# A change to a kernel

A Trainium2 kernel in raw Bass. Each change is traced through the code before it is run; then its result is given, and at the end why.

## The inputs

From the reference program:

~~~python
D_MODEL = 2048
BATCH = 1
SEQ = 256
DEPTH = 2
PLE_DIM = 256
EPS = 1e-6
RW_HEAD_DIM = 64
RW_WIDTH = D_MODEL // 4
RW_HEADS = RW_WIDTH // RW_HEAD_DIM
RW_DECAY_RANK = 32
RW_AAA_RANK = 32
RW_GATE_RANK = 96
RW_LN_EPS = 64e-5
RW_COLS = 3 * RW_WIDTH + RW_DECAY_RANK + RW_AAA_RANK + RW_GATE_RANK
GD_HEAD_DIM = 128
GD_WIDTH = 3 * D_MODEL // 8
GD_HEADS = GD_WIDTH // GD_HEAD_DIM
GD_CONV = 5
GD_CHUNK = 64
GD_COLS = 4 * GD_WIDTH + 4 * GD_HEADS
ML_V_DIM = 128
ML_QK_DIM = 64
ML_WIDTH = D_MODEL - RW_WIDTH - GD_WIDTH
ML_HEADS = ML_WIDTH // ML_V_DIM
ML_CHUNK = 64
ML_GATE_CAP = 15.0
ML_COLS = 2 * ML_HEADS * ML_QK_DIM + 2 * ML_WIDTH + 4 * ML_HEADS
N_IN = RW_COLS + GD_COLS + ML_COLS
D_FF = 11 * D_MODEL // 4
FFN_CONV = 3
kernel_name = "hybrid_rwkv7_gdn_mlstm_encoder"
~~~

The reference program's inputs, by name, type and shape:

~~~text
x: float32 [1, 256, 2048]
p: float32 [2, 1, 256, 256]
norm_mix: float32 [2, 2048]
w_in: float32 [2, 2048, 7120]
rw_shift_mu: float32 [2, 2, 1696]
rw_w0: float32 [2, 2, 512]
rw_w2: float32 [2, 2, 32, 512]
rw_a0: float32 [2, 2, 512]
rw_a2: float32 [2, 2, 32, 512]
rw_g2: float32 [2, 96, 512]
rw_k_k: float32 [2, 512]
rw_k_a: float32 [2, 512]
rw_r_k: float32 [2, 8, 64]
rw_ln_g: float32 [2, 512]
rw_ln_b: float32 [2, 512]
gd_conv_w: float32 [2, 5, 2304]
gd_a_log: float32 [2, 2, 6]
gd_dt_bias: float32 [2, 2, 6]
gd_norm_g: float32 [2, 128]
ml_i_bias: float32 [2, 2, 6]
ml_f_bias: float32 [2, 2, 6]
ml_norm_g: float32 [2, 768]
w_out: float32 [2, 2048, 2048]
norm_ffn: float32 [2, 2048]
w_up: float32 [2, 2048, 11264]
ffn_conv_w: float32 [2, 3, 11264]
ffn_conv_b: float32 [2, 11264]
w_down: float32 [2, 5632, 2048]
norm_ple: float32 [2, 2048]
w_ple_gate: float32 [2, 2048, 2048]
w_ple_proj: float32 [2, 256, 2048]
norm_final: float32 [2048]
~~~

## The kernel

This version passes the check below. Parts that the changes do not touch are left out, as marked.

~~~python
from contextlib import ExitStack
import math
import concourse.bass as bass
from concourse import mybir
from concourse.bass import ds
F32 = mybir.dt.float32
F32R = mybir.dt.float32r
BF16 = mybir.dt.bfloat16
I16 = mybir.dt.int16
ALU = mybir.AluOpType
ACT = mybir.ActivationFunctionType
AX_X = mybir.AxisListType.X
P = 128
# ... lines 14 to 17 left out
def trunk(nc, x, p, norm_mix, w_in, rw_shift_mu, rw_w0, rw_w2, rw_a0, rw_a2, rw_g2, rw_k_k, rw_k_a,
# ... lines 19 to 21 left out
    DEPTH, D, N_IN = w_in.shape
    T = x.shape[1]
    NT = T // P
    KT = D // P
# ... lines 26 to 32 left out
    GP, MP = GH // 2, MH // 2
    TAPS, FTAPS = gd_conv_w.shape[1], ffn_conv_w.shape[1]
    FF = w_down.shape[1]
    FT = FF // P
    PLE = p.shape[3]
    assert NT == 2 and GP == MP and rw_a2.shape[2] == RD and 2 * RD <= 64 and GH % 2 == 0 and MH % 2 == 0
    RING, KS = 4, 2
    KSLOTS = KT // KS
# ... lines 41 to 53 left out
    MIXED, BY_CHANNEL = ("rw", "lora", "gdq"), ("rw", "lora", "gdq", "mlq")
# ... lines 55 to 60 left out
    NO = D // 512
    NU = FT // 4
    SL_IN = 0
    SL_OUT = SL_IN + KSLOTS * NB
    SL_UP = SL_OUT + KSLOTS * NO
    SL_DOWN = SL_UP + 2 * KSLOTS * NU
    SL_PLE = SL_DOWN + NO * FT // KS
    SL = SL_PLE + KSLOTS * NO
    AHEAD = RING - 1
    TURN_SLOT = 3
    OUT_SLOTS = 2 * NO
# ... lines 72 to 78 left out
    rows, NR = {}, 0
# ... lines 80 to 82 left out
        rows[name] = NR
        NR += n
    PT = -(-NR // P)
    with ExitStack() as ctx:
        def mono(ap, k=None):
            return ap.rearrange("p a c -> p (a c)")
# ... lines 89 to 98 left out
        H = sb("H", [P, NT, D])
# ... lines 100 to 105 left out
        uhi, ulo = upair[:, :, 0, :], upair[:, :, 1, :]
# ... lines 107 to 125 left out
        small = sb("small", [P, 16])
# ... lines 127 to 148 left out
        TN = [sb(f"TN{d}", [P, 4, P]) for d in range(2)]
        TT = [sb(f"TT{d}", [P, 4, P]) for d in range(2)]
        XS = [sb(f"XS{d}", [P, 4, P]) for d in range(2)]
# ... lines 152 to 198 left out
        pT = XS[0][:, :, :].rearrange("p a c -> p (a c)").rearrange("p (k t) -> p k t", t=T)
        ps = [ctx.enter_context(nc.psum_tensor(f"ps{i}", [P, 512], F32)) for i in range(8)]
# ... lines 201 to 213 left out
        S = {n: sem(n) for n in NAMES}
# ... lines 215 to 268 left out
        def third(ap, k):
            return ap.rearrange("p (k c) -> p k c", k=k)
# ... lines 271 to 279 left out
        def _(sp):
            for t in range(NT):
                sp.dma_start(H[:, t, :], x[0, t * P:(t + 1) * P, :]).then_inc(S["h_in"], 16)
# ... lines 283 to 298 left out
            with sp.Fori(0, DEPTH) as L:
                base = sp.snap(L * SL)
                gated = sp.snap(L * NU + (NU + 1))
                for i, b in enumerate(blocks):
                    if i == 1:
# ... lines 304 to 306 left out
                        sp.wait_ge(S["ut_ready"], L * 24 + 8)
# ... lines 308 to 325 left out
                sp.wait_ge(S["ut_ready"], L * 24 + 16)
# ... lines 327 to 344 left out
            sp.wait_ge(S["ut_ready"], DEPTH * 24)
# ... lines 346 to 353 left out
        def _(pool):
# ... lines 355 to 393 left out
            with pool.Fori(0, DEPTH) as L:
                base = pool.snap(L * SL)
# ... lines 396 to 449 left out
                pool.wait_ge(S["slot_done"], base + (RING + SL_IN + KSLOTS * (NB - 1) + 2))
# ... lines 451 to 463 left out
                def split_lo(at_slot, slot):
                    pool.wait_ge(S["lo_ready"], at_slot + (RING + slot))
                    pool.wait_ge(S["hi_ready"], at_slot + (slot + 1))
                    pool.tensor_tensor(wlo[:, slot % RING, :, :], ring[:, slot % RING, :, :],
                                       whi[:, slot % RING, :, :].bitcast(F32), ALU.subtract).then_inc(S["lo_ready"], 1)
# ... lines 469 to 521 left out
        def _(pe):
# ... lines 523 to 528 left out
            def mm(o_, a, b, start, stop):
                return pe.matmul(o_, a, b, start=start, stop=stop, skip_group_check=True)
            def turn(o_, a):
                n = a.shape[0]
                return pe.transpose(o_, a, ident[0:n, 0:n])
            def slot_wait(base, slot):
                pe.wait_ge(S["lo_ready"], base + (RING + slot + 1))
# ... lines 536 to 545 left out
            def token_product(hi, lo, slot0, base, kt, bank_of, before=None, after=None, at_slot=None):
                for i in range(NO):
                    if before:
                        before(i)
                    for k in range(kt // KS):
                        slot = slot0 + kt // KS * i + k
                        if at_slot:
                            at_slot(i, k)
                        slot_wait(base, slot)
                        for t in range(NT):
                            for kk in range(KS):
                                c = KS * k + kk
                                last = product(ps[bank_of(i, t)][:, :], (hi[:, c, t * P:(t + 1) * P], lo[:, c, t * P:(t + 1) * P]),
                                               wparts(slot, kk, 0, 512), c == 0, c == kt - 1)
                        last.then_inc(S["slot_done"], 1)
                    if after:
                        after(i)
            def rw_norms(c, n, banks=(1, 5)):
                pe.wait_ge(S["rw_sq"], n + 1)
                mm(ps[banks[0]][:, 0:T], headones[:], ch[:, 2, :], True, True).then_inc(S["rw_ssq"], 1)
# ... lines 566 to 591 left out
            def invert(m2, nt, between=None, inside=None):
# ... lines 593 to 595 left out
                for lv in range(LEV):
                    for d in range(2):
# ... lines 598 to 606 left out
                        for j in range(4):
                            if lv < LEV - 1:
                                last = mm(ps[4 * d][:, j * P:(j + 1) * P], nt(d, j), TN[d][:, j, :], True, True)
                            else:
                                last = mm(ps[4 * d][:, 64 * j:64 * j + 64], nt(d, j)[E, :], TN[d][E, j, E], True, True)
                        last.then_inc(S["inv_x"], 1)
                    for d in range(2):
# ... lines 614 to 621 left out
                        if lv == LEV - 2:
                            for j in range(4):
                                last = mm(ps[4 * d][E, 64 * j:64 * j + 64], TT[d][:, j, E], XS[d][:, j, E], True, True)
                            last.then_inc(S["inv_q"], 1)
                        for j in range(4):
                            if lv < LEV - 1:
                                last = mm(ps[4 * d + 2][:, j * P:(j + 1) * P], XS[d][:, j, :], TT[d][:, j, :], True, True)
                            else:
                                last = mm(ps[4 * d + 2][:, 64 * j:64 * j + 64], XS[d][F, j, :], TT[d][F, j, F], True, True)
                        last.then_inc(S["inv_t"], 1)
                    if between and lv in between:
                        between[lv]()
            def inverted(m2, d):
                if d:
# ... lines 636 to 658 stand in the diff
                        for d in range(2):
                            last = mm(ps[banks[j]][:, d * T:(d + 1) * T], w2sb[RD * j:RD * (j + 1), d, c * P:(c + 1) * P],
                                      zlora[RD * j:RD * (j + 1), 0, :], True, True)
                    last.then_inc(S["lora_psum"], 1)
# ... lines 663 to 684 left out
                        last.then_inc(S["gate_psum"], 1)
                for i, (kind, b, c0, tiles) in enumerate(blocks):
                    if i >= 2:
                        pe.wait_ge(S["blk_evac"], nb + (i - 1))
# ... lines 689 to 707 stand in the diff
                            for kk in range(KS):
                                u = KS * k + kk
                                hi, lo = wparts(slot, kk, off, P)
                                mm(ps[g + c][:, :], hi, upair[:, u, :, :], u == 0, False)
                                last = mm(ps[g + c][:, 0:T], lo, uhi[:, u, :], False, u == KT - 1)
                        for t in range(0 if tiles else NT):
                            w = width((kind, b, c0, tiles))
                            for kk in range(KS):
                                u = KS * k + kk
                                last = product(ps[g + t][:, 0:w], (uhi[:, u, t * P:(t + 1) * P], ulo[:, u, t * P:(t + 1) * P]),
                                               wparts(slot, kk, 0, w), u == 0, u == KT - 1)
# ... lines 719 to 729 left out
                def rw_pair(c, more):
# ... lines 731 to 747 left out
                    def keys_turned():
                        for d in range(2):
                            pe.wait_ge(S["rw_scc"], n8 + (d + 5))
                            F = FIRST[d]
                            for j in range(2):
                                last = turn(ps[4 * d + 3][:, T + j * P:T + (j + 1) * P], KB[d][:, j, F * P:(F + 1) * P])
# ... lines 754 to 890 left out
                def out_slot(g, s, banks=OUT_BANKS):
# ... lines 892 to 897 left out
                    slot_wait(base, slot)
# ... lines 899 to 904 left out
                for i in range(GP):
# ... lines 906 to 946 left out
                    for h in range(2):
                        for t in range(NT):
                            last = turn(ps[3][:, (2 * h + t) * P:(2 * h + t + 1) * P], AR[h][:, t, 0, :])
# ... lines 950 to 958 left out
                    for d in range(2):
# ... lines 960 to 962 left out
                        for h in range(2):
                            last = mm(ps[4 * d][:, h * P:(h + 1) * P], TT[d][:, 2 * h + F, :], TN[d][:, 2 * h + F, :], True, True)
                        last.then_inc(S["gd_u"], 1)
                    pe.wait_ge(S["ml_numc"], n2 + 2)
                    for d in range(2):
                        F = FIRST[d]
                        pe.wait_ge(S["gd_uf"], n2 + (d + 1))
                        for h in range(2):
                            last = mm(ps[4 * d + 2][:, h * P:(h + 1) * P], XS[d][:, h, :], ufg[d][:, h, :], True, True)
# ... lines 972 to 996 left out
                    for s in range(6, OUT_SLOTS):
                        out_slot(i, s)
                turn_out(GP)
# ... lines 1000 to 1006 stand in the diff
                    if opening and g:
                        pe.wait_ge(S["rep_ready"], L * 2 + 2)
# ... lines 1009 to 1015 stand in the diff
                            turn_scales(L * 3 + 2, 7)
                        slot_wait(la, slot)
                        for c in range(4):
                            for kk in range(KS):
# ... lines 1020 to 1022 left out
                                last = mm(ps[4 * g + c][:, 0:T], lo, uhi[:, u, :], False, u == KT - 1)
                        last.then_inc(S["slot_done"], 1)
                for g in range(2):
                    up_block(pe.snap(L * NU), base, g, opening=True)
                with pe.Fori(1, NU) as i:
                    n = pe.snap(L * NU + i)
                    la = pe.snap(base + i * (2 * KSLOTS))
                    for g in range(2):
                        up_block(n, la, g)
                pe.wait_ge(S["up_gsum"], L * NU + (NU + 1))
                def between_slots(i, k):
                    if i == 2 and k == 0:
                        pe.wait_ge(S["up_vsum"], L * NU + (NU + 1))
# ... lines 1036 to 1050 stand in the diff
                            for t in range(NT):
                                last = turn(ps[7][:, (2 * kk + t) * P:(2 * kk + t + 1) * P], pin[:, t, kk * P:(kk + 1) * P])
                        last.then_inc(S["p_turned"], 1)
                def before(i):
# ... lines 1055 to 1071 stand in the diff
            def a(o_, i_, f, **kw):
                return act.activation(o_, i_, f, **kw)
            def squares(n, i, junk):
                act.drain()
                act.wait_ge(S["h_chunk"], n + (i + 1))
                for t in range(NT):
                    k = NO * t + i
                    if t:
                        act.drain()
                    a(junk, H[:, t, 512 * i:512 * i + 512], ACT.Square, accum_out=ssum[:, k:k + 1])
            def rms(q):
                for t in range(NT):
                    act.drain()
                    a(small[:, 12:12 + NO], ssum[:, NO * t:NO * (t + 1)], ACT.Copy, accum_out=small[:, t:t + 1])
                act.drain()
                return a(small[:, 2:2 + NT], small[:, 0:NT], ACT.Sqrt, scale=1.0 / D, bias=epsb[:, 0:1])\
                    .then_inc(S["rms_ready"], 1)
            def rsqrt(o_, i_, scale, bias):
                a(o_, i_, ACT.Ln, scale=scale, bias=bias)
                act.drain()
                return a(o_, o_, ACT.Exp, scale=-0.5)
            def rw_keys(c):
                kc = rows["k_k"] + c
                a(ch[:, 1, :], zrw[:, c + RC, :], ACT.Copy, scale=par[:, kc:kc + 1])
                act.drain()
                a(ch[:, 2, :], ch[:, 1, :], ACT.Square).then_inc(S["rw_sq"], 1)
            def rw_factors(c):
                for d in range(2):
                    last = a(ch[:, 5 - 5 * d, :], swa[c][:, 1, d, :], ACT.Identity,
                      scale=par[:, rows["k_a"] + c:rows["k_a"] + c + 1], bias=k_a1[:, c:c + 1])
                return last
            def rw_norms(c, n, logs, exps, banks=(1, 5)):
                if logs:
                    act.wait_ge(S["rw_ssq"], n + 1)
                    a(ch[:, 3, :], ps[banks[0]][:, 0:T], ACT.Ln, bias=epsb[:, 0:1])
                    if c > 1:
                        act.wait_ge(S["rw_var"], n - 1)
                        a(st[:, 2, :], st[:, 1, :], ACT.Ln, scale=1.0 / 64, bias=epsb[:, 1:2])
                if exps:
                    act.drain()
                    a(ch[:, 3, :], ch[:, 3, :], ACT.Exp, scale=-0.5)
                    if c > 1:
                        a(st[:, 2, :], st[:, 2, :], ACT.Exp, scale=-0.5).then_inc(S["rw_rstd"], 1)
                    rc = rows["r_k"] + c
                    a(ch[:, 2, :], zrw[:, c, :], ACT.Copy, scale=par[:, rc:rc + 1])
                    act.drain().then_inc(S["rw_rn"], 1)
                    act.wait_ge(S["rw_vt"], n + 1)
                    for j, turned in enumerate((Vr, Vm)):
                        last = a(mono(turned[c % 2], 2), ps[banks[1]][:, j * T:(j + 1) * T], ACT.Copy)
                    last.then_inc(S["rw_vtc"], 1)
            def rw_decays(c, n2, d):
                act.wait_ge(S["rw_cs"], n2 + (d + 1))
                for t in range(NT):
                    a(ew[d][:, 1, t * P:(t + 1) * P], up_to[d][:, t, :], ACT.Exp, scale=KAPPA, bias=mid[d][:, 5 + t:6 + t])
                act.drain()
                for t in range(NT):
                    a(sums[d][:, t, :], sums[d][:, t, :], ACT.Exp, scale=-KAPPA, bias=mid[d][:, t:t + 1])
                a(mid[d][:, 3 + c % 2:4 + c % 2], mid[d][:, 2:3], ACT.Exp, scale=-1.0)
                act.drain()
                a(third(ew[d][:, 2, :], 2), ahead_of[d], ACT.Copy, scale=-1.0).then_inc(S["rw_exp"], 1)
            def t1(m2, between=None):
                ml = act.snap(m2 * LEV)
                ms = act.snap(m2 * SMALL)
                for lv in range(LEV):
                    if lv == LEV - 2:
                        for d in range(2):
                            act.wait_ge(S["inv_q"], m2 + (d + 1))
                            a(TN[d][EARLY[d], :, EARLY[d]], ps[4 * d][EARLY[d], 0:2 * P].rearrange("p (j c) -> p j c", j=4), ACT.Copy)\
                                .then_inc(S["inv_tq"], 1)
                    for d in range(2):
# ... lines 1142 to 1147 left out
                        if lv < LEV - 1:
                            a(mono(TT[d][:, :, :], 4), ps[4 * d + 2][:, :], ACT.Copy).then_inc(S[f"inv_tt{d}"], 1)
# ... lines 1150 to 1153 left out
                        between(lv)
            def split_hi(base, landed, first, end):
                for slot in range(first, end):
                    w = slot_width(slot)
# ... lines 1158 to 1168 stand in the diff
                            k = 4 * g + c
                            last = a(uhi[:, k, t * P:(t + 1) * P], bank[:, c, :], ACT.Copy, scale=par[:, row + k:row + k + 1])
# ... lines 1171 to 1182 stand in the diff
                        return
                    if kind in MIXED:
                        act.wait_ge(S["blk_taps"], L * count_to(NB, MIXED) + count_to(i, MIXED))
                    else:
                        act.wait_ge(S["blk_evac"], L * NB + (i + 1))
                    if kind == "lora":
                        a(zlora[0:RD, 0, :], zlora[0:RD, 0, :], ACT.Tanh)
                        a(zlora[0:RG, 1, :], zlora[0:RG, 1, :], ACT.Sigmoid).then_inc(S["lora_act"], 1)
# ... lines 1191 to 1196 left out
                    if kind == "mlt":
                        z = zmt[:, :, max(MW, MT_W // 4 * b):min(2 * MW, MT_W // 4 * (b + 1))]
                        a(z, z, ACT.Sigmoid).then_inc(S["ml_sig"], 1)
                def lora(c, banks):
                    act.wait_ge(S["lora_psum"], L * 4 + (c + 1))
                    for j, nm in enumerate(("w0", "a0")):
                        for d in range(2):
                            col = rows[nm] + RC * d + c
                            last = a(swa[c][:, j, d, :], ps[banks[j]][:, d * T:(d + 1) * T], ACT.Sigmoid, bias=par[:, col:col + 1])
# ... lines 1206 to 1234 left out
                def centre(i):
# ... lines 1236 to 1239 left out
                    for c, w in enumerate(tiles):
# ... lines 1241 to 1244 left out
                        else:
                            col = rows["conv"] + TAPS // 2 * 3 * GH + 3 * b + c
                            sc, dst = par[:, col:col + 1], zgd[:, 3 * b + c, :]
                        last = a(dst, blk_raw[0:w, c, :], ACT.Copy, scale=sc)
                    last.then_inc(S["blk_centre"], 1)
                for i, (kind, b, c0, tiles) in enumerate(blocks):
# ... lines 1251 to 1259 stand in the diff
                            a(rstd_row, ps[3][:, 0:T], ACT.Copy).then_inc(S["rep_ready"], 1)
                        if k == 1 and i:
                            centre(i - 1)
                        if k == 6 and 0 < i < NB - 2:
# ... lines 1264 to 1267 left out
                    act.wait_ge(S["slot_done"], sl + (RING + end))
# ... lines 1269 to 1272 left out
                def gate_factors(lv):
                    if lv == 1:
                        act.wait_ge(S["gd_sp"], L + 1)
                        a(gpar[:, 1, :], gpar[:, 1, :], ACT.Exp)
                        a(gx[:, 1, :, :], gx[:, 1, :, :], ACT.Exp, scale=-1.0)
# ... lines 1278 to 1280 left out
                        a(gy[:, 1, :, :], gy[:, 0, :, :], ACT.Tanh, scale=1.0 / ML_GATE_CAP).then_inc(S["ml_tanh"], 1)
                    if lv == 3:
                        act.wait_ge(S["ml_f"], L + 1)
                        fg = gy[:, 1, :, 2 * MH:4 * MH]
                        a(fg, fg, ACT.Exp, scale=-1.0)
# ... lines 1286 to 1295 left out
                def rw_pair(c, more):
# ... lines 1297 to 1305 left out
                    def between_levels(lv):
# ... lines 1307 to 1315 left out
                        if lv == 1:
                            for d in range(2):
                                act.wait_ge(S["rw_sc"], n6 + (d + 5))
                                a(mono(KBt[d][:, :, :], 2), ps[4 * d + 3][:, T:2 * T], ACT.Copy).then_inc(S["rw_scc"], 1)
# ... lines 1320 to 1331 left out
                    for src, dst, k, done in (("rw_u", uf, 0, "rw_uf"), ("rw_pv2", rf, 1, "rw_rf2"), ("rw_u2", uf, 1, "rw_uf2")):
                        for d in range(2):
                            bank = {"rw_u": ps[4 * d][:, 0:P], "rw_pv2": ps[4 * d + 2][:, 0:P], "rw_u2": ps[4 * d][:, P:2 * P]}[src]
                            act.wait_ge(S[src], n2 + (d + 1))
                            a(dst[d][:, k, :], bank, ACT.Copy).then_inc(S[done], 1)
# ... lines 1337 to 1339 left out
                def ml_pair(n2, lv):
                    if lv == 2:
                        for d in range(2):
                            act.wait_ge(S["ml_arg"], n2 + (d + 1))
                            a(ml_flat(d), ml_flat(d), ACT.Exp, scale=-1.0).then_inc(S["ml_d"], 1)
                def turned_out(q):
                    for t in range(NT):
                        act.wait_ge(S["yt_psum"], q + (t + 1))
                        a(yhi[:, :, t * P:(t + 1) * P], third(ps[(1, 5)[t]][:, :], 4), ACT.Copy).then_inc(S["yt_hi"], 1)
# ... lines 1349 to 1356 left out
                for i in range(GP):
# ... lines 1358 to 1370 left out
                    if i == 0:
                        act.wait_ge(S["ml_backc"], L + 1)
                        a(mgates[:, 2, :, :], mgates[:, 1, :, :], ACT.Exp, scale=-1.0).then_inc(S["ml_expm"], 1)
# ... lines 1374 to 1381 left out
                    a(mono(Vt, 4), ps[2][:, :], ACT.Copy).then_inc(S["gd_vtc"], 1)
                    act.wait_ge(S["gd_kt"], n + 1)
                    a(mono(OT, 4), ps[3][:, :], ACT.Copy).then_inc(S["gd_ktc"], 1)
# ... lines 1385 to 1397 left out
                    for src, dst, lo, done in (("gd_u", ufg, 0, "gd_uf"), ("gd_us", KBt, T, "gd_usc")):
# ... lines 1399 to 1402 left out
                        for d in range(2):
                            act.wait_ge(S[src], n2 + (d + 1))
                            a(mono(dst[d][:, :, :], 2), ps[4 * d][:, lo:lo + T], ACT.Copy).then_inc(S[done], 1)
# ... lines 1406 to 1414 left out
                hq, uq = act.snap(L * (3 * NO) + NO), act.snap(L * 24 + 8)
                for i in range(NO):
                    first = SL_OUT + OUT_SLOTS * GP + 2 * i + AHEAD
# ... lines 1418 to 1421 left out
                    if i:
                        turned_hi("ut_psum", "ut_hi", uq, rows["norm1"], (i - 1,))
                turned_hi("ut_psum", "ut_hi", uq, rows["norm1"], (NO - 1,))
                def up_centre(i, n, g):
# ... lines 1426 to 1428 left out
                    for c in range(4):
                        tap = rows["fconv"] + FTAPS // 2 * 2 * FT + FT * g + c
                        bias = rows["fbias"] + FT * g + c
                        last = a(up_buf(g)[:, c, :], up_raw(g)[:, c, :], ACT.Identity, scale=par[:, ds(i * 4 + tap, 1)],
                                 bias=par[:, ds(i * 4 + bias, 1)])
                    last.then_inc(S["up_vact" if g else "up_gact"], 1)
                def up_block(i, n, sli, lai, g, before):
                    first = SL_UP + KSLOTS * g + AHEAD
                    split_hi(sli, lai, first, first + 1)
                    if before is None:
                        squares(hq, NO - 1, mono(XS[1][:, :, :]))
                    split_hi(sli, lai, first + 1, first + 2)
                    if before:
                        up_centre(*before)
                    else:
                        rms(L * 3 + 2)
                    split_hi(sli, lai, first + 2, first + 5)
# ... lines 1446 to 1448 left out
                    split_hi(sli, lai, first + 5, first + KSLOTS)
                    if before is None:
# ... lines 1451 to 1458 left out
                up_block(0, n0, sl, la, 0, None)
                up_block(0, n0, sl, la, 1, (0, n0, 0))
# ... lines 1461 to 1466 left out
                split_hi(sl, la, SL_DOWN + AHEAD, SL_DOWN + AHEAD + 2)
                up_centre(NU - 1, act.snap(L * NU + (NU - 1)), 1)
                hq, uq = act.snap(L * (3 * NO) + 2 * NO), act.snap(L * 24 + 16)
                for i in range(NO):
                    first = SL_DOWN + FT // KS * i + AHEAD
                    split_hi(sl, la, first if i else first + 2, first + TURN_SLOT)
                    if i:
# ... lines 1474 to 1492 stand in the diff
            rms(3 * DEPTH + 1)
            act.wait_ge(S["rstd_ready"], 3 * DEPTH + 1)
            for h in range(2):
                cols = slice(h * D // 2, (h + 1) * D // 2)
                a(weighted[:, 1, cols], weighted[:, 1, cols], ACT.Copy, scale=small[:, 5:6]).then_inc(S["fin_out1"], 1)
        @block.vector
        def _(v):
# ... lines 1500 to 1502 left out
            v.sem_inc(S["h_chunk"], NO)
            MUL, ADD, SUB, MAX, MIN = ALU.mult, ALU.add, ALU.subtract, ALU.max, ALU.min
            def row_scales(q):
                v.wait_ge(S["rms_ready"], q)
                v.reciprocal(small[:, 4:4 + NT], small[:, 2:2 + NT]).then_inc(S["rstd_ready"], 1)
            def take_params(n):
# ... lines 1509 to 1533 stand in the diff
                        for c in range(4 if row is not None else 0):
                            k = 4 * g + c
                            last = v.scalar_tensor_tensor(ulo[:, k, t * P:(t + 1) * P], bank[:, c, :], par[:, row + k:row + k + 1],
                                                          uhi[:, k, t * P:(t + 1) * P].bitcast(F32), MUL, SUB)
                        last.then_inc(S[ready_sem], 1)
            def add_taps(groups):
                for k in range(len(groups[0][2])):
                    for psum, z, taps in groups:
# ... lines 1542 to 1544 left out
                    if k < len(groups[0][2]) - 1:
                        v.drain()
                return last
            def add_residual(i, end, sl):
                v.wait_ge(S["slot_done"], sl + (RING + end))
                for t in range(NT):
                    hh = H[:, t, 512 * i:512 * i + 512]
                    last = v.tensor_tensor(hh, hh, ps[2 * i + t][:, :], ADD)
                last.then_inc(S["h_chunk"], 1)
            def invert_start(d, nt):
# ... lines 1555 to 1557 left out
                v.transpose(mono(TN[d][:, :, :], 4), mono(TT[d][:, :, :], 4)).then_inc(S["inv_tn1"], 1)
            def invert(m2, between=None, before_last=None):
                ml = v.snap(m2 * LEV)
                for lv in range(LEV):
                    for d in range(2):
# ... lines 1563 to 1565 left out
                        if lv < LEV - 1:
                            v.tensor_tensor(XS[d][:, :, :], third(ps[4 * d][:, :], 4), bmid(lev[d][:, lv + 1, :], 4), MUL)\
                                .then_inc(S["inv_xs"], 1)
                        else:
                            v.tensor_copy(XS[d][LATE[d], :, EARLY[d]], ps[4 * d][LATE[d], 0:2 * P].rearrange("p (j c) -> p j c", j=4))\
                                .then_inc(S["inv_xs"], 1)
                    for d in range(2):
# ... lines 1573 to 1575 left out
                        if lv < SMALL:
                            v.transpose(mono(TN[d][:, :, :], 4), ps[4 * d + 2][:, :]).then_inc(S["inv_tn"], 1)
                        elif lv == SMALL:
                            v.tensor_copy(mono(TT[0][:, :, :], 4), ps[2][:, :]).then_inc(S["inv_th"], 1)
# ... lines 1580 to 1589 left out
            def head_out(i, n, fam, gain, gate, col):
# ... lines 1591 to 1595 left out
                v.drain()
                o4 = OL.rearrange("p (h t) c -> p h t c", h=2)
                for t in range(NT):
                    last = v.tensor_tensor(YB[:, t, ds(i * T + col, T)].rearrange("p (h c) -> p h c", h=2), o4[:, :, t, :],
# ... lines 1600 to 1609 stand in the diff
                    v.memset(sums[d][:, :, P * d:P * d + 1], 0.0)
                    for t in range(NT):
                        o_, i_ = up_to[d][:, t, :], sw[:, t * P:(t + 1) * P]
                        if d:
# ... lines 1614 to 1625 left out
                def taps_of(i):
                    kind, b, c0, tiles = blocks[i]
                    groups = []
                    for c, w in enumerate(tiles):
                        if kind == "gdq":
                            z = zgd[:, 3 * b + c, :]
                            cols = [(k - TAPS // 2, rows["conv"] + k * 3 * GH + 3 * b + c) for k in range(TAPS) if k != TAPS // 2]
                        elif kind == "rw":
                            z = zrw[:, RC * b + c, :]
                            cols = [(-1, rows["mu"] + RC * b + c), (1, rows["mu1"] + RC * b + c)]
                        else:
                            z = zlora[0:w, c, :]
                            m = rows[("mu_wa", "mu_g")[c]]
                            cols = [(-1, m), (1, m + 1)]
                        groups.append((blk_raw[0:w, c, :], z, [(o_, par[0:w, m:m + 1]) for o_, m in cols]))
                    return groups
                for i, (kind, b, c0, tiles) in enumerate(blocks):
                    g = 4 * (1 - i % 2)
                    end = SL_IN + KSLOTS * (i + 1)
                    groups = taps_of(i - 1) if i and blocks[i - 1][0] in MIXED else []
# ... lines 1646 to 1652 stand in the diff
                                v.wait_ge(S["blk_centre"], L * count_to(NB, MIXED) + count_to(i - 1, MIXED))
                            else:
                                v.drain()
                            last = add_taps([(raw, z, taps[k:k + 1]) for raw, z, taps in groups])
# ... lines 1657 to 1677 left out
                    else:
                        v.wait_ge(S["slot_done"], sl + (RING + end))
                        zt, w = (zgt, GT_W // 2) if kind == "gdt" else (zmt, MT_W // 4)
                        for t in range(NT):
                            last = v.tensor_scalar(zt[:, t, w * b:w * b + w], ps[g + t][:, 0:w], small[:, 4 + t:5 + t], None, MUL)
# ... lines 1683 to 1802 left out
                def ml_pair(i, n, n2, stage):
                    if stage == 0:
# ... lines 1805 to 1810 left out
                        v.tensor_copy(small[0:MH, 8:10], ident[0:MH, ds(i * 2, 2)]).then_inc(S["ml_in"], 1)
# ... lines 1812 to 1851 left out
                for i in range(GP):
# ... lines 1853 to 1910 left out
                    for d in range(2):
                        v.wait_ge(S["gd_state"], n2 + (d + 1))
                        v.tensor_copy(mono(S0g[d], 2), ps[4 * d + 2][:, 0:T]).then_inc(S["gd_s0"], 1)
# ... lines 1914 to 1941 left out
                    if i == GP - 1:
                        v.wait_ge(S["lo_ready"], sl + (RING + SL_OUT + OUT_SLOTS * GP))
# ... lines 1944 to 1950 left out
                uq = v.snap(L * 24 + 8)
                for i in range(NO):
                    first = SL_OUT + OUT_SLOTS * GP + 2 * i + AHEAD
# ... lines 1954 to 1968 left out
                def up_taps(i, n, g):
# ... lines 1970 to 1972 left out
                    groups = []
                    for c in range(4):
                        taps = [(k - FTAPS // 2, par[:, ds(i * 4 + (rows["fconv"] + k * 2 * FT + FT * g + c), 1)])
                                for k in range(FTAPS) if k != FTAPS // 2]
                        groups.append((up_raw(g)[:, c, :], up_buf(g)[:, c, :], taps))
                    last = add_taps(groups)
                    last.then_inc(S["up_vconv" if g else "up_gconv"], 1)
                def up_block(sli, g, before):
                    first = SL_UP + KSLOTS * g + AHEAD
                    split_lo(sli, first, first + 1)
                    if before:
                        i, n, gg = before
                        up_sum(n, gg)
                        split_lo(sli, first + 1, first + 3)
                        up_taps(i, n, gg)
                        split_lo(sli, first + 3, first + KSLOTS)
                    else:
                        split_lo(sli, first + 1, first + 2)
                        row_scales(L * 3 + 2)
                        split_lo(sli, first + 2, first + KSLOTS)
                n0 = v.snap(L * NU)
                up_block(sl, 0, None)
                v.wait_ge(S["rep_ready"], L * 2 + 2)
                up_block(sl, 1, (0, n0, 0))
# ... lines 1997 to 2001 left out
                split_lo(sl, SL_DOWN + AHEAD, SL_DOWN + AHEAD + 1)
                up_sum(v.snap(L * NU + (NU - 1)), 1)
                split_lo(sl, SL_DOWN + AHEAD + 1, SL_DOWN + AHEAD + 2)
                up_taps(NU - 1, v.snap(L * NU + (NU - 1)), 1)
                uq = v.snap(L * 24 + 16)
                for i in range(NO):
                    first = SL_DOWN + FT // KS * i + AHEAD
                    split_lo(sl, first if i else first + 2, first + TURN_SLOT)
                    if i:
                        turned_lo("ut_hi", "ut_ready", uq, rows["norm2"], (i - 1,))
# ... lines 2012 to 2022 stand in the diff
                        v.wait_ge(S["p_turned"], L + 1)
                        v.tensor_copy(pT[:, :, :].rearrange("p k t -> p (k t)"), ps[7][:, :]).then_inc(S["pt_ready"], 1)
                    v.wait_ge(S["ple_sig"], L * NO + (i + 1))
# ... lines 2026 to 2032 stand in the diff
                        last = v.tensor_tensor(hh, hh, mono(TN[t][:, :, :], 4), ADD)
                    last.then_inc(S["h_chunk"], 1)
                v.drain().then_inc(S["h_ready"], 1)
            v.wait_ge(S["nf_in"], 16)
            for t in range(NT):
                v.tensor_tensor(weighted[:, t, :], H[:, t, :], Z[:, 0:D], MUL)
            v.drain()
            v.wait_ge(S["rms_ready"], 3 * DEPTH + 1)
            v.reciprocal(small[:, 4:4 + NT], small[:, 2:2 + NT]).then_inc(S["rstd_ready"], 1)
            v.drain()
            for h in range(2):
                cols = slice(h * D // 2, (h + 1) * D // 2)
                v.tensor_scalar(weighted[:, 0, cols], weighted[:, 0, cols], small[:, 4:5], None, MUL).then_inc(S["fin_out0"], 1)
# ... lines 2046 to 2065 left out
~~~

## The check

Each version is built for the chip and then run in the instruction-level simulator with its race detector on. The run must end, and the outputs must be finite and agree with the reference within bounds. A version can fail by a data race, a semaphore race, a deadlock, NaN or inf, wrong values, a read of memory that it has not written, or a refusal by the build. The simulator fills memory that was never written with NaN and refuses most reads of bytes that still belong to an earlier tile.

## Change 1, to the kernel above

~~~diff
--- before.py
+++ after.py
@@ -636,23 +636,24 @@
                     pe.wait_ge(S["inv_tt1"], m2 * (LEV // 2) + LEV)
                 else:
                     pe.wait_ge(S["inv_th"], m2 + 2)
+            def turn_chunk(q, g, bank):
+                pe.wait_ge(S["h_chunk"], q)
+                for t in range(NT):
+                    for c in range(4):
+                        last = turn(ps[bank + t][:, c * P:(c + 1) * P], H[:, t, (4 * g + c) * P:(4 * g + c + 1) * P])
+                    last.then_inc(S["ut_psum"], 1)
+            for g in range(2):
+                turn_chunk(NO, g, 2 * g)
             pe.wait_ge(S["rows_in"], ROWS_TOTAL)
             turn_params((6, 7))
             for L in range(DEPTH):
                 base = pe.snap(L * SL)
-                def turn_chunk(n, g, bank=None):
-                    pe.wait_ge(S["h_chunk"], L * (3 * NO) + (n * NO + g + 1))
-                    for t in range(NT):
-                        for c in range(4):
-                            last = turn(ps[(2 * g if bank is None else bank) + t][:, c * P:(c + 1) * P], H[:, t, (4 * g + c) * P:(4 * g + c + 1) * P])
-                        last.then_inc(S["ut_psum"], 1)
+                hq = L * (3 * NO)
                 def turn_scales(q, bank):
                     pe.wait_ge(S["rstd_ready"], q)
                     for t in range(NT):
                         last = mm(ps[bank][:, t * P:(t + 1) * P], small[:, 4 + t:5 + t].to_broadcast([P, P]), ident[:], True, True)
                     last.then_inc(S["rep_psum"], 1)
-                for g in range(2):
-                    turn_chunk(0, g)
                 nb = pe.snap(L * NB)
                 def lora(c, banks):
                     for j in range(2):
@@ -689,19 +690,18 @@
                     g = 4 * (1 - i % 2)
                     if i == 0:
                         pe.wait_ge(S["par_ready"], L + 1)
-                        pe.wait_ge(S["h_chunk"], L * (3 * NO) + NO)
+                        pe.wait_ge(S["ut_ready"], L * 24 + (4 if L else 2))
                     if i == 1:
                         pe.wait_ge(S["rep_ready"], L * 2 + 1)
                     for k in range(KSLOTS):
                         slot = SL_IN + KSLOTS * i + k
-                        if i == 0 and k == 6:
-                            pe.wait_ge(S["ut_ready"], L * 24 + 8)
+                        if i == 0 and k in (2, 4, 6):
+                            pe.wait_ge(S["ut_ready"], L * 24 + (k + 2))
+                        if i == 0 and k == 2:
+                            for g in (2, 3):
+                                turn_chunk(hq + NO, g, 2 * (g - 2))
+                        if i == 0 and k == 7:
                             turn_scales(L * 3 + 1, 3)
-                        if i == 0 and k % 2 == 0:
-                            pe.wait_ge(S["ut_ready"], L * 24 + (k + 2))
-                        if i == 0 and k in (1, 3):
-                            pe.wait_ge(S["ut_ready"], L * 24 + (k + 1))
-                            turn_chunk(0, 2 + k // 2, k // 2 * 2)
                         slot_wait(base, slot)
                         for c in range(len(tiles or ())):
                             off = 2 * RD * c if kind == "lora" else P * c
@@ -1000,7 +1000,7 @@
                 pe.wait_ge(S["wo_evac"], L * (GP * NO) + GP * NO)
                 for s in range(OUT_SLOTS):
                     if s > 1 and s % 2:
-                        turn_chunk(1, s // 2 - 1)
+                        turn_chunk(hq + (NO + s // 2), s // 2 - 1, 2 * (s // 2 - 1))
                     out_slot(GP, s, [(2 * i, 2 * i + 1) for i in range(NO)])
                 def up_block(n, la, g, opening=False):
                     pe.wait_ge(S["up_vsum" if g else "up_gsum"], n + 1)
@@ -1009,7 +1009,7 @@
                     for k in range(KSLOTS):
                         slot = SL_UP + KSLOTS * g + k
                         if opening and g == 0 and k == 1:
-                            turn_chunk(1, NO - 1)
+                            turn_chunk(hq + 2 * NO, NO - 1, 2 * (NO - 1))
                         if opening and g == 0 and k % 2 == 0:
                             pe.wait_ge(S["ut_ready"], L * 24 + (8 + max(4, k + 2)))
                         if opening and g == 0 and k == 6:
@@ -1036,15 +1036,19 @@
                     if i == 0 and k == (FT - 4) // KS:
                         pe.wait_ge(S["up_done"], L * NU + (NU + 1))
                     if i > 0 and k == TURN_SLOT:
-                        turn_chunk(2, i - 1)
+                        turn_chunk(hq + (2 * NO + i), i - 1, 2 * (i - 1))
                 token_product(ghi, glo, SL_DOWN, base, FT, lambda i, t: 2 * i + t, at_slot=between_slots)
-                turn_chunk(2, NO - 1)
                 def channels(i, k):
                     if i == 1 and k == 4:
                         pe.wait_ge(S["rows_in"], L * ROWS_TOTAL + 2 * ROWS_TOTAL)
+                        pe.wait_ge(S["h_chunk"], hq + (3 * NO + 1))
                         turn_params((6, 7))
+                    if i == 0 and k == 1:
+                        turn_chunk(hq + 3 * NO, NO - 1, 2 * (NO - 1))
                     if i == 0 and k % 2 == 0:
-                        pe.wait_ge(S["ut_ready"], L * 24 + (16 + max(4, k + 2)))
+                        pe.wait_ge(S["ut_ready"], L * 24 + (16 + max(6, k + 2)))
+                    if i == NO - 1 and k in (5, 6) and L + 1 < DEPTH:
+                        turn_chunk(hq + (3 * NO + NO - 1), k - 5, 4 + 2 * (k - 5))
                     if i == 0 and k == KSLOTS - 1:
                         pe.wait_ge(S["pin_in"], L * 16 + 16)
                         for kk in range(PLE // P):
@@ -1055,17 +1059,17 @@
                     if i >= 2:
                         pe.wait_ge(S["h_chunk"], L * (3 * NO) + (3 * NO + i - 1))
                 def after(i):
-                    if i == 1:
+                    if i == 2:
                         pe.wait_ge(S["par_ready"], L + 2)
                     if i == 0:
                         pe.wait_ge(S["proj_in"], L * 48 + 48)
                         pe.wait_ge(S["pt_ready"], L + 1)
                     for t in range(NT):
                         for k in range(PLE // P):
-                            last = mm(ps[4 * (i % 2) + 2 + t][:, :], pT[:, k, t * P:(t + 1) * P],
+                            last = mm(ps[4 * (1 - i % 2) + 2 + t][:, :], pT[:, k, t * P:(t + 1) * P],
                                       projw[:, k, 512 * i:512 * i + 512], k == 0, k == PLE // P - 1)
                     last.then_inc(S["ple_psum"], 1)
-                token_product(uhi, ulo, SL_PLE, base, KT, lambda i, t: 4 * (i % 2) + t, before, after, channels)
+                token_product(uhi, ulo, SL_PLE, base, KT, lambda i, t: 4 * (1 - i % 2) + t, before, after, channels)
         @block.scalar
         def _(act):
             act.wait_ge(S["consts"], 1)
@@ -1158,11 +1162,11 @@
                     act.wait_ge(S[f"landed{slot % RING}"], landed + 16 * (slot // RING + 1))
                     act.wait_ge(S["slot_done"], base + (slot + 1))
                     a(whi[:, slot % RING, :, 0:w], ring[:, slot % RING, :, 0:w], ACT.Copy).then_inc(S["hi_ready"], 1)
-            def turned_hi(psum_sem, hi_sem, q8, row=None, groups=range(4), banks=8):
+            def turned_hi(psum_sem, hi_sem, q8, row=None, groups=range(4), first=0):
                 for g in groups:
                     for t in range(NT):
                         act.wait_ge(S[psum_sem], q8 + (2 * g + t + 1))
-                        bank = third(ps[2 * g % banks + t][:, :], 4)
+                        bank = third(ps[(first + 2 * g) % 8 + t][:, :], 4)
                         if row is None:
                             last = a(uhi[:, 4 * g:4 * g + 4, t * P:(t + 1) * P], bank, ACT.Copy)
                         for c in range(4 if row is not None else 0):
@@ -1171,12 +1175,14 @@
                         last.then_inc(S[hi_sem], 1)
             for i in range(NO - 1):
                 squares(0, i, mono(XS[1][:, :, :]))
-            split_hi(0, 0, 0, AHEAD)
+            split_hi(0, 0, 0, 1)
+            act.wait_ge(S["par_ready"], 1)
+            for g in range(2):
+                turned_hi("ut_psum", "ut_hi", 0, rows["norm0"], (g,))
+                split_hi(0, 0, 1 + g, 2 + g)
             for L in range(DEPTH):
                 sl = act.snap(L * SL)
                 la = act.snap(L * (16 * SL // RING))
-                act.wait_ge(S["par_ready"], L + 1)
-                turned_hi("ut_psum", "ut_hi", act.snap(L * 24), rows["norm0"], banks=4)
                 def activated(i):
                     kind, b = blocks[i][:2]
                     if kind in ("rw", "mlq") or (kind, b) == ("mlt", 0):
@@ -1251,9 +1257,10 @@
                     end = SL_IN + KSLOTS * (i + 1)
                     for k in range(1, KSLOTS + 1):
                         split_hi(sl, la, end - KSLOTS + AHEAD + (k - 1), end - KSLOTS + AHEAD + k)
-                        if i == 0 and k == 1:
+                        if i == 0 and k in (1, 2):
+                            turned_hi("ut_psum", "ut_hi", L * 24, rows["norm0"], (1 + k,), first=4)
+                        if i == 0 and k == 4:
                             squares(act.snap(L * (3 * NO)), NO - 1, mono(XS[1][:, :, :]))
-                        if i == 0 and k == 2:
                             rms(L * 3 + 1)
                         if i == 0 and k == KSLOTS:
                             act.wait_ge(S["rep_psum"], L * 2 + 1)
@@ -1474,19 +1481,26 @@
                         squares(hq, i - 1, mono(scores[1][:, 0, :, :]))
                         turned_hi("ut_psum", "ut_hi", uq, rows["norm2"], (i - 1,))
                     split_hi(sl, la, first + TURN_SLOT, first + FT // KS)
-                turned_hi("ut_psum", "ut_hi", uq, rows["norm2"], (NO - 1,))
-                squares(hq, NO - 1, mono(XS[1][:, :, :]))
-                rms(L * 3 + 3)
                 for i in range(NO):
                     end = SL_PLE + KSLOTS * (i + 1)
-                    split_hi(sl, la, end - KSLOTS + AHEAD, end + AHEAD)
+                    for k in range(KSLOTS):
+                        split_hi(sl, la, end - KSLOTS + AHEAD + k, end - KSLOTS + AHEAD + (k + 1))
+                        if i == 0 and k == 0:
+                            turned_hi("ut_psum", "ut_hi", uq, rows["norm2"], (NO - 1,))
+                        if i == 0 and k == 3:
+                            squares(hq, NO - 1, mono(XS[1][:, :, :]))
+                            rms(L * 3 + 3)
+                        if i == NO - 1 and k == 5 and L + 1 < DEPTH:
+                            act.wait_ge(S["par_ready"], L + 2)
+                        if i == NO - 1 and k in (5, 6) and L + 1 < DEPTH:
+                            turned_hi("ut_psum", "ut_hi", L * 24 + 24, rows["norm0"], (k - 5,), first=4)
                     if i:
                         squares(act.snap(L * (3 * NO) + 3 * NO), i - 1, mono(XS[1][:, :, :]))
                     else:
                         act.wait_ge(S["rstd_ready"], L * 3 + 3)
                     act.wait_ge(S["slot_done"], sl + (RING + end))
                     for t in range(NT):
-                        last = a(mono(TN[t][:, :, :], 4), ps[4 * (i % 2) + t][:, :], ACT.Sigmoid, scale=small[:, 4 + t:5 + t])
+                        last = a(mono(TN[t][:, :, :], 4), ps[4 * (1 - i % 2) + t][:, :], ACT.Sigmoid, scale=small[:, 4 + t:5 + t])
                     last.then_inc(S["ple_sig"], 1)
             a(small[:, 10:11], epsb[:, 0:1], ACT.Sqrt)
             squares(3 * NO * DEPTH, NO - 1, mono(XS[1][:, :, :]))
@@ -1509,25 +1523,26 @@
                 v.wait_ge(S["par_turned"], n)
                 v.tensor_copy(par[:, 0:4 * P], ps[6][:, :])
                 v.tensor_copy(par[:, 4 * P:PT * P], ps[7][:, 0:(PT - 4) * P])
-                v.drain()
+                v.drain().then_inc(S["par_ready"], 1)
+            def mix_params():
                 for dst, m0, m1, k in ((0, rows["mu"], rows["mu"] + 3 * RC, 3 * RC), (3 * RC, rows["mu_wa"], rows["mu_wa"] + 1, 1),
                                        (3 * RC + 1, rows["mu_g"], rows["mu_g"] + 1, 1)):
                     v.tensor_tensor(mu_mid[:, dst:dst + k], par[:, m0:m0 + k], par[:, m1:m1 + k], ADD)
                 v.drain()
                 v.tensor_scalar(k_a1[:, :], par[:, rows["k_a"]:rows["k_a"] + RC], -1.0, 1.0, MUL, ADD)
                 v.tensor_scalar(mu_mid[:, :], mu_mid[:, :], -1.0, 1.0, MUL, ADD)
-                v.drain().then_inc(S["par_ready"], 1)
+                v.drain()
             def split_lo(base, first, end):
                 for slot in range(first, end):
                     w = slot_width(slot)
                     v.wait_ge(S["hi_ready"], base + (slot + 1))
                     v.tensor_tensor(wlo[:, slot % RING, :, 0:w], ring[:, slot % RING, :, 0:w],
                                     whi[:, slot % RING, :, 0:w].bitcast(F32), SUB).then_inc(S["lo_ready"], 1)
-            def turned_lo(hi_sem, ready_sem, q8, row=None, groups=range(4), banks=8):
+            def turned_lo(hi_sem, ready_sem, q8, row=None, groups=range(4), first=0):
                 for g in groups:
                     for t in range(NT):
                         v.wait_ge(S[hi_sem], q8 + (2 * g + t + 1))
-                        bank = third(ps[2 * g % banks + t][:, :], 4)
+                        bank = third(ps[(first + 2 * g) % 8 + t][:, :], 4)
                         if row is None:
                             last = v.tensor_tensor(ulo[:, 4 * g:4 * g + 4, t * P:(t + 1) * P], bank,
                                                    uhi[:, 4 * g:4 * g + 4, t * P:(t + 1) * P].bitcast(F32), SUB)
@@ -1600,10 +1615,12 @@
                                            gate(t), MUL)
                 last.then_inc(S[fam + "_done"], 1)
             take_params(1)
-            split_lo(0, 0, AHEAD)
+            split_lo(0, 0, 1)
+            for g in range(2):
+                turned_lo("ut_hi", "ut_ready", 0, rows["norm0"], (g,))
+                split_lo(0, 1 + g, 2 + g)
             for L in range(DEPTH):
                 sl = v.snap(L * SL)
-                turned_lo("ut_hi", "ut_ready", v.snap(L * 24), rows["norm0"], banks=4)
                 def rw_decays(c, d):
                     v.wait_ge(S["lora_ready"], L * 4 + (c + 1))
                     sw = swa[c][:, 0, d, :]
@@ -1646,7 +1663,10 @@
                     rounds = len(groups[0][2]) if groups else 0
                     for k in range(KSLOTS):
                         split_lo(sl, end - KSLOTS + AHEAD + k, end - KSLOTS + AHEAD + k + 1)
-                        if i == 0 and k == 1:
+                        if i == 0 and k < 2:
+                            turned_lo("ut_hi", "ut_ready", L * 24, rows["norm0"], (2 + k,), first=4)
+                        if i == 0 and k == 3:
+                            mix_params()
                             row_scales(L * 3 + 1)
                         if k < rounds:
                             if k == 0:
@@ -2012,11 +2032,16 @@
                     split_lo(sl, first + TURN_SLOT, first + FT // KS)
                     add_residual(i, SL_DOWN + FT // KS * (i + 1), sl)
                 v.drain().then_inc(S["h_ready"], 1)
-                turned_lo("ut_hi", "ut_ready", uq, rows["norm2"], (NO - 1,))
-                row_scales(L * 3 + 3)
                 for i in range(NO):
                     end = SL_PLE + KSLOTS * (i + 1)
-                    split_lo(sl, end - KSLOTS + AHEAD, end + AHEAD)
+                    for k in range(KSLOTS):
+                        split_lo(sl, end - KSLOTS + AHEAD + k, end - KSLOTS + AHEAD + (k + 1))
+                        if i == 0 and k == 0:
+                            turned_lo("ut_hi", "ut_ready", uq, rows["norm2"], (NO - 1,))
+                        if i == 0 and k == 3:
+                            row_scales(L * 3 + 3)
+                        if i == NO - 1 and k in (5, 6) and L + 1 < DEPTH:
+                            turned_lo("ut_hi", "ut_ready", L * 24 + 24, rows["norm0"], (k - 5,), first=4)
                     if i == 1:
                         take_params(L + 2)
                     if i == 0:
@@ -2026,7 +2051,7 @@
                     v.wait_ge(S["ple_psum"], L * NO + (i + 1))
                     for t in range(NT):
                         s_ = mono(TN[t][:, :, :], 4)
-                        v.tensor_tensor(s_, s_, ps[4 * (i % 2) + 2 + t][:, :], MUL)
+                        v.tensor_tensor(s_, s_, ps[4 * (1 - i % 2) + 2 + t][:, :], MUL)
                     v.drain()
                     for t in range(NT):
                         hh = H[:, t, 512 * i:512 * i + 512]
~~~

### Trace

1. The hunks, in order.
- PE prologue: `turn_chunk(q, g, bank)` now sits outside the layer loop. Layer 0's chunks 0 and 1 go to banks 0-3 before `rows_in`. `hq = L * 12`.
- PE block 0: the waits become `ut_ready` 2 or 4, then 4, 6, 8. Chunks 2 and 3 are turned at k=2 into banks 0-3, and `turn_scales` moves to k=7 in bank 3.
- PE out and up: the same turns, with explicit counts and banks.
- PE down/PLE: the last norm2 turn moves to PLE i=0, k=1, banks 6,7. The next layer's chunks 0 and 1 are turned at i=3, k=5,6, banks 4-7. The PLE banks are flipped, the `par_ready` wait moves to i=2, and a new `h_chunk` wait stands before `turn_params`.
- ACT: `turned_hi` takes `first`; the prologue, block 0 and PLE interleave splits with turned chunks.
- DVE: `par_ready` is raised on the drain after the copies; `mix_params` runs at block 0, k=3; `turned_lo` is placed to match ACT.

2. Constants: KT=16, KSLOTS=8, NO=4, NT=2, RING=4, AHEAD=3. Each chunk adds 2 to `ut_psum`, so a layer has 24: norm0 is 1-8, norm1 9-16, norm2 17-24. The next layer's chunks 0,1 are awaited at `L * 24 + 24` plus 1-4, which equals the next layer's 1-4. With `L + 1 < DEPTH` the total stays 48, which SP's `DEPTH * 24` wait needs.

3. Do writer and reader agree on banks? In the prologue PE uses `2 * g` (0,1 and 2,3), and readers with first=0 compute 0 and 2. In block 0 PE uses `2 * (g - 2)`, and readers compute (4+4)%8=0 and (4+6)%8=2. At the end of PLE PE uses 4 and 6, and readers compute 4 and 6. Norm1 and norm2 chunk 3 use 6,7 on both sides. They agree everywhere.

4. Are the `h_chunk` counts right? DVE starts with `sem_inc(h_chunk, NO)`, so layer L reaches 12L+4, +8 after out, +12 after down, and +12+i+1 after PLE chunk i. `hq + (NO + s // 2)` at s=3 is 12L+5 for chunk 0, as before. `hq + 3 * NO` is down complete. `hq + 15` at PLE i=3 is PLE chunks 0-2 done, so H chunks 0 and 1 are final there. Block 0 of layer 1 waits 12+4, all of PLE.

5. Block 0, layer 0. Slot k reads u=2k,2k+1. k=0 has `ut_ready` 2 (u 0-3), k=2 has 4, k=4 has 6, k=6 has 8; each covers its u. The turns at k=2 overwrite banks 0-3 only after `ut_ready` 4, which follows ACT's and DVE's reads of those banks. Block 0 accumulates in banks 4-7, from which `par` was copied; `par_ready` 1 is raised on the drain after that copy.

6. Can block 0 stall? ACT k=1 splits slot 3 (`slot_done` needs 4, the initial credit) and waits for chunk 2, which PE turns before slot 2, whose split is already done in the prologue. ACT k=2 splits slot 4, needing slot 0 done, and takes chunk 3. ACT k=4 splits slot 6, needing slot 2, then squares and rms. DVE k=3 splits slot 6 and does `row_scales`. PE reaches k=7 after slot 6, so `rstd_ready` can arrive; ACT k=8 splits slot 10, needing slot 6, then waits `rep_psum`. No cycle appears.

7. `turn_scales` writes bank 3 at k=7. Its last readers are chunk 3's t=1 reads, and k=6 waits `ut_ready` 8. Block 1 has g=0 and reuses bank 3 only after `rep_ready`. That closes.

8. `mix_params` no longer precedes `par_ready`; can ACT read `mu_mid` too early? ACT's `centre(0)` runs at block 1, k=1, after its own `rep_psum` wait at block 0, k=8. `rep_psum` comes from PE after `rstd_ready`, which DVE raises on the reciprocal after `mix_params` and its final drain. `k_a1` is read later still. The chain orders both.

9. PLE opening. PE k=0 writes banks 4,5, last holding norm2 chunk 2. `max(6, k + 2)` waits for its readers, and down i=2 was added before that chunk was turned. At k=1 the turn into 6,7 waits 12L+12, the last `add_residual`, which read 6,7. ACT at k=0 has split slot 3 and waits for this turn; PE slots 0-2 were split in the down loop, so PE gets there. At k=6 `ut_ready` 8 frees 6,7; the `pin` turns use 7 at k=7, and `pt_ready` precedes the i=0 projection into 6,7. PE i=1 uses banks 0-3, freed by norm2 chunks 0 and 1 being ready.

10. `turn_params((6, 7))` at i=1, k=4: the i=0 projection in 6,7 is read by DVE's MUL, and the new wait `hq + (3 * NO + 1)` follows that. DVE i=0 needs splits through block 1's slot 2, `p_turned`, `ple_psum` and `ple_sig`, none depending on PE beyond k=4 of i=1. `take_params` comes after DVE's i=1 splits, reaching block 2's slot 2, which needs block 1's slot 6 only. PE meets no `par_ready` wait before `after(2)`, where 6,7 are next written. Both hazard and cycle close.

11. PLE i=2 writes 4,5 after `before(2)` (12L+13: chunk 0 done). i=3 writes 0-3 after `before(3)` (12L+14: chunk 1 done). At i=3, k=5,6 the early turns write 4-7; 12L+15 means chunk 2 is finished, so the sigmoid (through `ple_sig`) and DVE's MUL have read them.

12. Do the early `uhi`/`ulo` writes of chunks 0,1 overtake PE's PLE reads? i=3 reads c 0-3 at k=0,1 and c 4-7 at k=2,3. The turns are issued at k=5,6, and the Trainium skill's TensorE page states that matmuls start and complete in program order, a transpose being a matmul. So `ut_psum` implies those reads are over. Chunks 2,3 are rewritten only after the next block's k=2 turns, behind all of PLE.

13. Stall at that point? ACT k=5 splits next slot 0, needing PLE slot 4 done, then `par_ready` L+2 (raised in DVE's i=1), then waits on the k=5 turn. PE's h_chunk 15 needs DVE i=2, which needs `ple_psum` 3 from `after(2)`, already issued, and `ple_sig` 3, whose ACT splits need block 2's slot 6. k=6 and 7 need slots 5 and 6 of i=3. All progress.

14. In layer 1, `ut_ready` 28 at i=0 follows the readers of 4-7, and 12+4 before the k=2 turns follows PLE i=3's readers of 0-3. That closes the boundary.

15. ACT and DVE remainder: ACT's `squares` for PLE i-1 waits `h_chunk`, so `TN` is free before its sigmoid. The moved rms at i=0, k=3 precedes the i=1 squares that overwrite `ssum`, with drains between. `take_params` overwrites `par` after DVE's `turned_lo` waited on `ut_hi` for norm2 chunk 3. No open hazard is left there.

16. Left out are lines 523-528 (whether PE waits for `ident` before its now earlier first transposes) and possible aliases of `upair`. The printed lines show no fault. The riskiest new access is the early overwrite of `uhi` chunks 0,1 and banks 4-7 in PLE i=3, closed by `turn_chunk(hq + (3 * NO + NO - 1), k - 5, 4 + 2 * (k - 5))` and PE order. The forecast is a pass, with a race through an unseen wait as the main remaining risk.

Verdict before the run: it passes the check (chance of passing: 77 in 100).

### Result

The version failed with a data race.

~~~text
PsumBankConflict: PSUM bank conflict (core 0): Activation READ(ps3) and the earlier PE WRITE(ps3) both use PSUM bank 3, partitions 0-31, and nothing orders them: the earlier instruction is PE instruction #88 and engine Activation is only synchronized with PE instructions through #69.
Prior Instruction I-3520 :  PE Matmult out=[dt.float32@ps3_set:[[512, 128], [1, 512]]] in=[dt.float32r@upair_53_set+3584:[[8192, 128], [1, 512]], dt.float32r@whi_51_set+3584:[[4096, 128], [1, 128]]] start_tensor_calc=False stop_tensor_calc=False tile_size=(128, 128) tile_position=(0, 0) 
Current Instruction I-16495 : ACT Activation wait:S[ut_psum]>=8 out=[dt.float32r@upair_53_set+6272:[[8192, 128], [1, 128]]] in=[dt.float32@ps3_set:[[512, 128], [1, 128]], 0, dt.float32@par_55_set+12:[[640, 128], [1, 1]], 0] func=ActivationFunctionType.Copy 
~~~

## Trying a fix

ACT, waiting `ut_psum` >= 8, reads chunk 3, t=1, from bank 3. PE #88 writes that bank and lies beyond #69, the last turn that the wait covers. PE #88 has `upair` offset 3584 = 7 * 512 and `whi` offset 3584 = 3 * 1024 + 512: block 0, k=3, kk=1, c=0, so `ps[g + c]` should be bank 4. The added `for g in (2, 3):` rebinds the block's `g = 4 * (1 - i % 2)`, leaving 3. From k=2 on, block 0 accumulates in banks 3-6 instead of 4-7. A repair must keep g at 4 through all slots; a separate loop name does so, whereas an added wait would leave the sums in wrong banks. The other new `g` loops close before a block sets its own.

~~~diff
--- before.py
+++ after.py
@@ -699,6 +699,6 @@
                             pe.wait_ge(S["ut_ready"], L * 24 + (k + 2))
                         if i == 0 and k == 2:
-                            for g in (2, 3):
-                                turn_chunk(hq + NO, g, 2 * (g - 2))
+                            for chunk in (2, 3):
+                                turn_chunk(hq + NO, chunk, 2 * (chunk - 2))
                         if i == 0 and k == 7:
                             turn_scales(L * 3 + 1, 3)
~~~

With `g` left at 4, block 0 keeps all eight slots in banks 4-7, and the turned chunks have banks 0-3 to themselves until `turn_scales` at k=7, behind `ut_ready` 8. The patch adds no wait and changes no count. The remaining risk is a second fault that this early stop hid, most likely in the new PLE interleaving or the early turns across the layer boundary; the printed waits there appear sufficient, so a pass is expected. Chance of passing: 84 in 100.

The patched version passed the check.

The pass confirms that `g` was the fault: with the name kept at 4, block 0 and the chunks turned at k=2 no longer meet in a bank, and the moved turns and flipped PLE banks pass as well. The rename cures it, adds no order and gives up no overlap. No printed place repeats the slip. The run tests all hunks together, none alone, and the patched version was not run on a chip.

## Why change 1 failed

A Python `for` statement does not open a scope of its own: its variable is that of the enclosing function and keeps its last value. In the earlier kernel the calls inside the slot loop bound no loop variable, and `for g in range(2):` stood before the block loop, so `g` held from the head of a block to its end.

The fault is real on a chip as well. The deciding rule is in the message, and the Trainium skill's PSUM page agrees: a TensorE write and a ScalarE read on one bank and quadrant at once raise `PSUM_COLLISION`. Apart from timing, block 0's sums are split, k=0,1 starting at bank 4 and later slots at bank 3 (not run).

The trace in hindsight. Step 5 went wrong: "Block 0 accumulates in banks 4-7". It took `g` from the head of the block and carried it past k=2 without checking whether anything inside the loop assigned it. Running k=2 with the value of `g` written down gives 3.

Step 3 compared the turns' own banks with their readers and was right, but never asked what the loop variable displaced. Step 7's "That closes" is false too: it considers only chunk 3's t=1 reads of bank 3 before `turn_scales`, while block 0's misplaced matmuls also write there, and the scales would land on one of its partial sums. Step 16's "The printed lines show no fault" is false, since the rebinding and the later use of `g` are both printed. It also ranked the PLE overwrite as the riskiest new access; the patched version keeps that code and passes, so the place to look was block 0.

To carry over. When a change adds a Python loop inside an unrolled builder loop, check whether its variable is already in use in the same function, and recompute every later index that uses the name, such as the PSUM bank, with the value left behind.
